# A change to a kernel

A Trainium2 kernel in Tile. Each change is traced through the code before it is run; then its result is given, and at the end why.

## The inputs

From the reference program:

~~~python
D_MODEL = 1024
BATCH = 1
SEQ = 128
DEPTH = 1
DEC_BATCH = 1
DEC_SEQ = 128
PAST_LEN = 128
GRID_W = 64
D_INNER = 2 * D_MODEL
HEAD_DIM = 64
N_HEADS = D_INNER // HEAD_DIM
N_GROUPS = 8
HEADS_PER_GROUP = N_HEADS // N_GROUPS
D_STATE = 128
SSM_CONV = 5
CHUNK = 128
D_XBC = D_INNER + 2 * N_GROUPS * D_STATE
D_CONF = D_MODEL
CONF_KERNEL = 31
N_EXPERTS = 32
TOP_K = 4
D_EXPERT = D_MODEL
SWIGLU_LIMIT = 7.0
SWIGLU_ALPHA = 1.702
D_IN_PROJ = D_INNER + D_XBC + 2 * N_HEADS + 2 * D_CONF + 2 * D_MODEL
EPS = 1e-6
kernel_name = "hybrid_ssd_conformer_moe_diffusion_step"
~~~

The reference program's inputs, by name, type and shape:

~~~text
x_prompt: float32 [1, 128, 1024]
x_sample: float32 [1, 128, 1024]
state_ssm: float32 [1, 1, 2, 32, 64, 128]
c: float32 [1, 1024]
c_ctx: float32 [1024]
w_ada: float32 [1, 1024, 6144]
b_ada: float32 [1, 6144]
norm_mix: float32 [1, 1024]
norm_ffn: float32 [1, 1024]
w_in: float32 [1, 1024, 10304]
ssm_conv_w: float32 [1, 5, 4096]
ssm_conv_b: float32 [1, 4096]
dt_bias: float32 [1, 2, 32]
a_log: float32 [1, 2, 32]
d_skip: float32 [1, 32]
ssm_norm_w: float32 [1, 2048]
w_ssd_out: float32 [1, 2048, 1024]
conf_dw_w: float32 [1, 31, 1024]
conf_dw_b: float32 [1, 1024]
conf_ln_w: float32 [1, 1024]
conf_ln_b: float32 [1, 1024]
w_conf_out: float32 [1, 1024, 1024]
b_conf_out: float32 [1, 1024]
b_gate: float32 [1, 2048]
w_o: float32 [1, 1024, 1024]
w_router: float32 [1, 1024, 32]
b_router: float32 [1, 32]
w_gu: float32 [1, 32, 1024, 2048]
b_gu: float32 [1, 32, 2048]
w_down: float32 [1, 32, 1024, 1024]
b_down: float32 [1, 32, 1024]
norm_final: float32 [1024]
~~~

## The kernel

This version passes the check below. Parts that the changes do not touch are left out, as marked.

~~~python
from contextlib import ExitStack
import numpy as np
import concourse.bass as bass
import concourse.tile as tile
from concourse import mybir
from concourse._compat import with_exitstack
F32 = mybir.dt.float32
F32R = mybir.dt.float32r
BF16 = mybir.dt.bfloat16
I32 = mybir.dt.int32
U32 = mybir.dt.uint32
AF = mybir.ActivationFunctionType
ALU = mybir.AluOpType
PSUM = bass.MemoryType.PSUM
ET = mybir.EngineType
ALL = [ET.PE, ET.DVE, ET.Activation, ET.Pool, ET.SP]
P = 128
D = 1024
KC = D // P
T = 256
NG = 8
NE = 32
TOPK = 4
CAP = 64
# ... lines 25 to 32 left out
REGS = 8
# ... lines 34 to 51 left out
NOUT = 144
@with_exitstack
def hybrid_step(ctx, tc, A):
    nc = tc.nc
    V, S, G, PE = nc.vector, nc.scalar, nc.gpsimd, nc.tensor
    con = ctx.enter_context(tc.tile_pool(name="con", bufs=1))
# ... lines 58 to 60 left out
    mixer = ctx.enter_context(ExitStack())
    mc = mixer.enter_context(tc.tile_pool(name="mc", bufs=1))
    gpool = mixer.enter_context(tc.tile_pool(name="gpool", bufs=1))
    weights = mixer.enter_context(ExitStack())
# ... lines 65 to 67 left out
    phase = weights.enter_context(ExitStack())
# ... lines 69 to 71 left out
    def bank(tag, name, bufs):
        return ps.tile([P, 512], F32, name=name, tag=tag, bufs=bufs)
    last_load = [None]
    def piece(pool, name, src, shape):
        t = pool.tile(shape, F32, name=name, tag="r")
        last_load[0] = nc.sync.dma_start(t, src)
        return t
    cT = s1.tile([P, KC, 2], F32, name="cT", tag="m40", bufs=2)
    nc.sync.dma_start(cT, A["c_pack"])
    xn = keep.tile([P, KC, T], F32, name="xn", tag="xn", bufs=1)
    S.dma_start(xn, A["x_pack"])
    prm = mc.tile([P, NPRM], F32, name="prm", tag="prm")
    S.dma_start(prm, A["prm"])
# ... lines 85 to 91 left out
    ada_w = A["w_ada"].rearrange("l (k p) n -> p (l k) n", p=P)
# ... lines 93 to 120 left out
    half = slice(0, 64), slice(64, P)
# ... lines 122 to 130 left out
    one = con.tile([P, 1], F32, name="one")
    V.memset(one, 1.0)
    b_gt = mc.tile([P, P], BF16, name="b_gt")
    V.tensor_scalar(b_gt, jp, 0.0, None, op0=ALU.is_gt)
    def fill(n, tag, bufs, after=None):
        t = bank(tag, f"fill{tag}{n}", bufs)
        with tc.issue_after(after.ins) if after else ExitStack():
            for _ in range(n):
                ins = PE.matmul(t.rearrange("p (a b) -> p a b", b=P), b_one, b_one.unsqueeze(1).to_broadcast([P, 4, P]),
                                start=True, stop=True, skip_group_check=True)
# ... lines 141 to 145 left out
    for i in range(4):
        r = slice(32 * i, 32 * i + 32)
# ... lines 148 to 155 left out
    def rstd_of(sums, scale, eps, name, n=2):
        v = wk.tile([P, n], F32, name=name + "v", tag="rv", bufs=2)
        V.tensor_scalar(v, sums, scale, eps, op0=ALU.mult, op1=ALU.add)
# ... lines 159 to 166 left out
    def col_sums(out, sq, k, last):
        for s in range(2):
            ins = PE.matmul(out[:, s:s + 1], sq[:, s * P:(s + 1) * P], one,
                            start=(k == 0 and s == 0), stop=last, skip_group_check=True)
        return ins
    th = s1.tile([P, KC, 2], F32, name="th", tag="m41", bufs=2)
    S.activation(th, cT, AF.Tanh, scale=0.5)
# ... lines 174 to 179 left out
    def ada_products(c, w, out, start, stop, r0=0):
        for r, part in enumerate(w, r0):
            for j in range(4):
                PE.matmul(out[32 * j:32 * j + 32, :], sc_[:, 4 * r + j, 6 - 2 * c:38 - 2 * c], part[:, j, :],
                          start=(start and r == 0), stop=(stop and r == 1), skip_group_check=True)
    def to_mod(rows, i, n, by):
        pc = bank("E", f"pc{i}", 1)
        for b in range(4):
            PE.matmul(pc[:, 2 * n * b:2 * n * (b + 1)], rows[:, b * P:(b + 1) * P], selp[:, 0:2 * n], start=True, stop=True)
        V.tensor_tensor(mod.rearrange("p (i b) s -> p i b s", b=4)[:, i:i + (n - 1) * by + 1:by],
                        pc[:, 0:8 * n].rearrange("p (b i s) -> p i b s", b=4, i=n),
                        col("b_ada", 0, 48).rearrange("p (i b) -> p i b", b=4)[:, i:i + (n - 1) * by + 1:by]
                        .unsqueeze(3).to_broadcast([P, n, 4, 2]), ALU.add)
    fill(20, "C", 2)
# ... lines 194 to 203 left out
    fill(8, "C", 2, bcast_rows(rb0, r0))
# ... lines 205 to 210 left out
    def modulate(h, pm, meanwhile=None):
# ... lines 212 to 216 left out
        ks = slice(4 * h, 4 * h + 4)
# ... lines 218 to 220 left out
        for k in range(4 * h, 4 * h + 4):
            for s in range(2):
                sl = slice(s * P, (s + 1) * P)
                (G if k % 4 == 2 else V).tensor_scalar(xn[:, k, sl], xn[:, k, sl], a1[:, k, s:s + 1], mod[:, k, s:s + 1], op0=ALU.mult, op1=ALU.add)
# ... lines 225 to 230 left out
    with tc.issue_after(last_load[0].ins):
        last_load[0] = nc.sync.dma_start(w_dt, A["w_dt"])
        nc.sync.dma_start(hcol, A["head_cols"])
# ... lines 234 to 238 left out
    def split(hi, lo, w, m, ks):
# ... lines 240 to 244 left out
        with tc.issue_after(last_act[0].ins) if m == P and ks.stop - ks.start < KC else ExitStack():
            S.copy(hi[:, ks, 0:m], w[:, ks])
        V.tensor_tensor(lo[:, ks, 0:m], w[:, ks], hi[:, ks, 0:m], ALU.subtract)
    def ahead(n):
        while len(staged) < n:
            w = next(blocks, None)
            if w is None:
                return
            m = w.shape[-1]
            pool = stg[nsplit[0] % len(stg)]
            hi = pool.tile([P, KC, P], F32R, name=f"wh{nsplit[0]}", tag="whi")
            lo = pool.tile([P, KC, P], F32R, name=f"wl{nsplit[0]}", tag="wlo")
            for ks in (slice(0, 4), slice(4, 8)) if nsplit[0] < NSPLIT else (slice(0, KC),):
                if ks.start:
                    late.append((hi, lo, w, m, ks))
                else:
                    split(hi, lo, w, m, ks)
            nsplit[0] += 1
            staged.append((hi, lo, m))
    def proj(out, hi_m, lo_m, first=True, last=True, late=False):
        ahead(1)
        hi, lo, n = staged.pop(0)
        ahead(AHEAD)
        order = [(w, m, k) for ks in ((range(KC - 2), range(KC - 2, KC)) if late else (range(KC),)) for w, m in ((hi, hi_m), (hi, lo_m), (lo, hi_m)) for k in ks]
        for i, (w, m, k) in enumerate(order):
            last_wo[0] = PE.matmul(out, w[:, k, 0:n], m[:, k, :], start=first and i == 0, stop=last and i == len(order) - 1,
                      skip_group_check=True)
    def proj_h(out):
        proj(out, hT[:, 0], hT[:, 1])
    def proj_halves(outs):
        ahead(len(outs))
        pm = bank("D", "pm1", 1)
        w = [load_ada(i) for i in (1, 3)]
        with tc.issue_after(last_load[0].ins):
            for i in range(2):
                last_load[0] = nc.sync.dma_start(first_in[i][:, 4:8], w_in[i][:, 4:8])
        def products(j, h, parts=range(3), ks=range(4)):
            (out, c0), (hi, lo, n) = outs[j], staged[0 if h else j]
            for i in parts:
                wt, m = ((hi, 0), (lo, 0), (hi, 1))[i]
                for k in (4 * h + k for k in ks):
                    PE.matmul(out[0:n, c0:c0 + T], wt[:, k, 0:n], hT[:, m, k, :], start=h + c0 + i == 0 and k == 0,
                              stop=h == 1 and i == 2 and k == KC - 1, skip_group_check=True)
        products(0, 0)
        ada_products(0, w[0], pm, True, False)
        products(1, 0)
        products(2, 0)
        ada_products(1, w[1], pm, False, True)
        products(3, 0, (0, 1))
        split(*late[0])
        modulate(1, pm, lambda: [products(3, 0, (2,)), products(4, 0)])
        for x in late[1:]:
            split(*x)
        for j in range(len(outs)):
            products(j, 1)
            staged.pop(0)
            ahead(AHEAD)
    w_in = A["w_in_pack"]
    w_cf = A["w_conf_out"].rearrange("l (k p) n -> p (l k) n", p=P)
    w_so = A["w_ssd_out"].rearrange("l (k p) n -> p (l k) n", p=P)
    w_o = A["w_o"].rearrange("l (k p) n -> p (l k) n", p=P)
    mx, nun, ready = [], [0], {}
    npc_ins, last_early = [None], [None]
    w_gu, w_dn = A["w_gu"], A["w_down"]
    def place(i, name, h):
        if i < NUNIT - 2:
            return mx[i + 1].tile([P, 4 * D], F32, name=name, tag="w")
        if i == NUNIT - 2:
            return ypool.tile([P, 4 * D], F32, name=name, tag="y")
        if h:
            return keep.tile([P, 2 * D], F32, name=f"{name}b", tag="xn", bufs=1)
        return mx[0].tile([P, 2 * D], F32, name=f"{name}a", tag="w")
    def load_unit(u, h):
        e, c = divmod(u, 6)
        src, k = (w_gu[0, e, 256 * c:256 * c + 256], 2) if c < 4 else (w_dn[0, e, 512 * (c - 4):512 * (c - 3)], 4)
        src = src.rearrange("(p k) n -> p k n", k=k)
        t = place(u % NUNIT, f"w{e}_{c}", h)
        if u % NUNIT == NUNIT - 1:
            k //= 2
            src = src[:, h * k:h * k + k]
# ... lines 325 to 331 stand in the diff
    def open_places(*sizes):
        for n in sizes:
            mx.append(ctx.enter_context(tc.tile_pool(name=f"mx{len(mx)}", bufs=1, side="right")))
    def early_pieces(n):
        with tc.issue_after(last_load[0].ins):
            for _ in range(n):
                u, h = early.pop(0)
                ready[u, h] = load_unit(u, h)
                last_early[0] = npc_ins[0]
    early = [(NUNIT - 1, 0), (0, 0), (NUNIT - 2, 0), (1, 0), (2, 0)]
    pieces = {}
    def load_pieces(n):
        for u in range(nun[0], min(n, 6 * NE)):
            for h in parts(u):
                pieces.setdefault(u // 6, []).extend(ready.pop((u, h), None) or load_unit(u, h))
        nun[0] = max(nun[0], n)
    first_in = []
    def weight_blocks():
        def load(name, src):
            w = piece(ring(), name, src, [P, KC, 256])
            return [w[:, :, i * P:(i + 1) * P] for i in range(2)]
        def load_in(i):
            if i < 2:
                with tc.issue_after(last_load[0].ins):
                    w = ring().tile([P, KC, 256], F32, name=f"win{i}", tag="r")
                    last_load[0] = nc.sync.dma_start(w[:, 0:4], w_in[i][:, 0:4])
                first_in.append(w)
                return [w[:, :, j * P:(j + 1) * P] for j in range(2)]
            with tc.issue_after(last_load[0].ins) if i < 4 else ExitStack():
                return load(f"win{i}", w_in[i])
        gp = []
        def gate_blocks(n):
            for _ in range(2 * n):
                if not gp:
                    gp.extend(load_in(32 + gp_n[0]))
                    gp_n[0] += 1
                yield gp.pop(0)
        gp_n = [0]
        yield w_dt
        for c in range(8):
            yield from load_in(c)
        for q in range(4):
            for i in range(6):
                yield from load_in(8 + 6 * q + i)
            yield from gate_blocks(GATES[q])
        yield from gate_blocks(8 - sum(GATES))
        for c in range(8):
            w = load(f"wso{c}", w_so[:, c // 4 * KC:(c // 4 + 1) * KC, c % 4 * 256:(c % 4 + 1) * 256])
            early_pieces({2: 1, 3: 1, 5: 1}.get(c, 0))
            yield from w
        for c in range(4):
            w = piece(ring(), f"wcf{c}", w_cf[:, c // 2 * 4:c // 2 * 4 + 4, c % 2 * 512:(c % 2 + 1) * 512], [P, 4, 512])
            w = w.rearrange("p k (i n) -> p i k n", n=P)
            yield w[:, 0:2]
            yield w[:, 2:4]
        for c in range(4):
            with tc.issue_after(last_early[0].ins) if c == 1 else ExitStack():
                w = load(f"wo{c}", w_o[:, :, c * 256:(c + 1) * 256])
            yield from w
    blocks = weight_blocks()
    cw = s1.tile([P, 192], F32, name="cw")
    V.tensor_scalar(cw, col("conv_w", 0, 192), 0.5, None, op0=ALU.mult)
    bg = mc.tile([P, 16], F32, name="bg")
    V.tensor_scalar(bg, col("b_gate", 0, 16), 0.5, None, op0=ALU.mult)
    pdt = bank("A", "pdt", 3)
    first_glu = [bank("A", f"pglu{j}", 3) for j in range(2)]
    with tc.manual_schedule(engines={mybir.EngineType.PE}):
        proj_halves([(pdt, 0)] + [(pg, c) for pg in first_glu for c in (0, T)])
    nega = s1.tile([64, 1], F32, name="nega")
    S.activation(nega, hcol[:, 1:2], AF.Exp)
    V.tensor_scalar(nega, nega, -1.0, None, op0=ALU.mult)
    x_ = s1.tile([64, T], F32, name="dtx", tag="cacc", bufs=2)
    S.activation(x_, pdt[0:64, 0:T], AF.Identity, bias=hcol[:, 0:1])
    u_ = s1.tile([64, T], F32, name="dtu", tag="cacc", bufs=2)
    V.scalar_tensor_tensor(u_, x_, -1.0, x_, op0=ALU.mult, op1=ALU.min)
    S.activation(u_, u_, AF.Exp)
    z_ = s1.tile([64, T], F32, name="dtz", tag="ctan", bufs=2)
# ... lines 409 to 449 left out
    def conv_load(c):
        buf = (gpool, ypool)[c % 2].tile([P, 2 * 8 * IMW + 1024], F32, name=f"im{c}", tag=("gs", "y")[c % 2])
        im = buf[:, 0:16 * IMW].rearrange("p (b w) -> p b w", b=16)
        src = dru[c].rearrange("(b c) (l w) -> (c l) b w", b=16, l=2)
        for h in range(4):
            nc.sync.dma_start(im[32 * h:32 * h + 32], src[:, :, h:h + IMW])
        return im, buf[:, 16 * IMW:]
    def conv_tile31(t, im, wst):
        with tc.issue_after(last_act[0].ins):
# ... lines 459 to 463 left out
        pc = bank("C", f"pcv{t}", 2)
        for h in range(2):
            for j in range(4):
                for b in range(4):
                    PE.matmul(pc[32 * b:32 * b + 32, h * NOUT:(h + 1) * NOUT], wst[:, 4 * h + b, j, :],
                              im[:, 8 * (t % 2) + 4 * h + b, 4 * j:4 * j + NOUT],
                              start=(j == 0), stop=(j == 3), skip_group_check=True)
            S.activation(cq[:, t, h, :], pc[:, h * NOUT:(h + 1) * NOUT], AF.Identity, bias=col("dw_b", 2 * t + h))
# ... lines 472 to 488 left out
    def glu(j):
# ... lines 490 to 492 left out
        else:
            pg = bank("A", f"pglu{j}", 3)
# ... lines 495 to 503 left out
        for r in range(2):
            o = SEG_IN + SEG[1 + r]
            sl = slice(P + 64 * r, P + 64 * r + 64)
            V.scalar_tensor_tensor(up[:, :, o:o + 32], t[:, sl].rearrange("p (n l) -> p l n", l=2), 1.0,
                                   pg[:, sl].rearrange("p (n l) -> p l n", l=2),
# ... lines 509 to 513 left out
    def zgate(j):
        pz = bank("A", f"pz{j}", 3)
# ... lines 516 to 519 left out
        S.activation(t, pz, AF.Tanh, scale=0.5)
# ... lines 521 to 524 left out
    def conv_tile(acc, i, src, t):
        src = src.rearrange("p (s l) -> p s l", s=2)
        S.activation(acc[:, i], src, AF.Identity, scale=cw[:, 64 + t:65 + t], bias=cw[:, 160 + t:161 + t])
        for k in (0, 1, 3, 4):
            o = k - 2
            a, b = max(0, -o), P - max(0, o)
            V.scalar_tensor_tensor(acc[:, i, :, a:b], src[:, :, a + o:b + o], cw[:, k * 32 + t:k * 32 + t + 1],
# ... lines 532 to 538 left out
    def xbc(g):
        out = []
        for name, tiles in (("xs", (2 * g, 2 * g + 1)), ("bc", (16 + g, 24 + g))):
            pp = bank("A", f"p{name}{g}", 3)
# ... lines 543 to 550 left out
    def ssd_group(g):
        xs, bc = ssd_in[g]
        h0 = s1.tile([P, 2, 256], F32, name=f"h0_{g}", tag="h0", bufs=2)
        with tc.issue_after(last_act[0].ins):
            S.dma_start(h0, A["state_pack"][g])
        ptx = bank("C", f"ptx{g}", 2)
# ... lines 557 to 562 left out
        pG = bank("C", f"pG{g}", 2)
# ... lines 564 to 579 left out
        py = bank("D", f"py{g}", 1)
# ... lines 581 to 584 left out
        for s in range(2):
# ... lines 586 to 592 left out
            for i, (d, l, w, m) in enumerate(((0, 1, 0, m4[0][:, 1]), (1, 0, 3, m4[1][:, 0]), (0, 1, 1, ac[0][:, 0]),
                                              (1, 0, 2, ac[1][:, 1]), (0, 0, 1, m4[0][:, 0]), (1, 1, 2, m4[1][:, 1]))):
                PE.matmul(psv[:, :, half[l]], r_half[:, w:w + 2].rearrange("p a k -> p (a k)"), m,
                          start=i == 0, stop=i == 5, skip_group_check=True)
# ... lines 597 to 601 left out
            for t in range(2):
                for hh in range(2):
                    h = 2 * t + hh
                    PE.matmul(pyv[64 * hh:64 * hh + 64, t, s, :], xt[:, s, h, :], pm[:, h, :],
                              start=not started, stop=False, skip_group_check=True)
# ... lines 607 to 614 left out
        pyo = bank("C", f"pyo{g}", 2)
# ... lines 616 to 622 left out
        for t in range(2):
            PE.matmul(pyv[:, t, 1, :], yo[:, 0, 2 * t:2 * t + 2, :], ident, start=False, stop=True, skip_group_check=True)
        yield
        pst = bank("C", f"pst{g}", 2)
# ... lines 627 to 632 left out
        S.dma_start(A["o_state"][g], sto)
# ... lines 634 to 656 left out
    def layer_norm():
# ... lines 658 to 660 left out
        cs = xc.rearrange("p k t -> p (k t)")[:, 0:8 * NOUT].rearrange("p (k t) -> p k t", k=4)
        parts = ((0, 64, 0), (P, 32, SEG[1]), (P + 64, 32, SEG[2]))
        add_tiles(cs, cu, False)
        ct = cs[:, 2:4].rearrange("p k t -> p (k t)")[:, 0:T]
        for t, n, a in parts:
            c0, c1 = (cs[:, i].rearrange("p (l n) -> p n l", l=2)[:, a:a + n] for i in range(2))
# ... lines 667 to 690 left out
        for k in range(0, KC, 2):
            two = xc[:, k:k + 2]
            V.tensor_tensor(two, two, rbl[:, None, 0:T].to_broadcast([P, 2, T]), ALU.mult)
            for i in (k, k + 1):
                S.activation(xc[:, i, :], xc[:, i, :], AF.Identity, scale=lnh[:, i:i + 1], bias=lnh[:, 8 + i:9 + i])
            S.activation(xt2[:, k:k + 2], two, AF.Tanh)
            V.scalar_tensor_tensor(two, xt2[:, k:k + 2], 1.0, two, op0=ALU.add, op1=ALU.mult)
            yield
    conv_q, ssd_q, ssd_in, loaded = [conv()], [], {}, {}
    def step(q, n):
# ... lines 701 to 706 left out
    def run(unit, steps=2):
        for _ in unit:
            step(ssd_q, steps)
    def ada_unit(i):
        c = i % 4
        out = bank("C", f"pm{i}", 2)
# ... lines 713 to 725 left out
    def split_bias():
        f = s1.tile([P, 512], F32, name="bf", tag="sto", bufs=1)
        nc.sync.dma_start(f, A["b_gu"][0].rearrange("e (q n) -> (e q) n", q=4))
# ... lines 729 to 734 left out
    for j in range(KC):
        if j == 6:
            with tc.issue_after(last_load[0].ins):
                split_bias()
        if j == 3:
            with tc.issue_after(last_load[0].ins):
                nc.sync.dma_start(w_cd, A["conv_pack"])
                nc.sync.dma_start(w_r, A["w_router"].rearrange("l (k p) e -> p (l k) e", p=P))
                nc.sync.dma_start(b_r, A["b_router"])
        for n, _ in enumerate(glu(j)):
            step(conv_q, 1)
            if n == 0 and j % 2 == 0 and j:
                loaded[j // 2 - 1] = conv_load(j // 2 - 1)
    def gates(j):
        pg = bank("A", f"pgt{j}", 3)
        for i in range(2):
            o = pg[:, i * T:(i + 1) * T]
            proj_h(o)
            S.activation(gt[:, j + i, :], o, AF.Tanh, scale=0.5, bias=bg[:, j + i:j + i + 1])
            yield
    gate_q = list(range(0, 16, 2))
    for g in range(NG):
        if g:
            ada[4 + g] = load_ada(4 + g)
        for n, _ in enumerate(xbc(g)):
            step(conv_q, 1)
            step(ssd_q, 2)
            if g == n == 0:
                loaded[3] = conv_load(3)
        if g == 0:
            step(conv_q, 1000)
# ... lines 766 to 781 left out
    step(ssd_q, 1000)
    phase.close()
    s2 = phase.enter_context(tc.tile_pool(name="s2", bufs=1))
    sc = phase.enter_context(ExitStack())
    s3 = sc.enter_context(tc.tile_pool(name="s3", bufs=1))
    chl = [pool.tile([P, 2, 4, T], F32R, name=f"chl{h}", tag="chl") for h, pool in enumerate((s3, s2))]
    sy = [phase.enter_context(ExitStack()) for _ in range(2)][::-1]
# ... lines 789 to 791 left out
    for h in range(4):
        sl, k = slice(4 * h, 4 * h + 4), slice(4 * (h % 2), 4 * (h % 2) + 4)
        hi, lo = (yhl[h // 2][:, i, k] for i in range(2))
        S.copy(hi, yT[:, sl])
        V.tensor_tensor(lo, yT[:, sl], hi, ALU.subtract)
# ... lines 797 to 803 left out
    pos = [bank("A", f"pso{j}", 3) if j < 6 else bank("B", f"pso{j}", 1) for j in range(0, KC, 2)]
    def ssd_out(hf):
        for j in range(KC):
            o = pos[j // 2][:, j % 2 * T:(j % 2 + 1) * T]
            proj(o, yhl[hf][:, 0], yhl[hf][:, 1], first=hf == 0 and j % 2 == 0, last=hf == 1)
# ... lines 809 to 818 left out
    step(ssd_q, 1000)
    xT = keep.tile([P, KC, T], F32, name="xT", tag="cu")
    S.dma_start(xT, A["x_pack"])
# ... lines 822 to 825 left out
    pcs = [bank("A", f"pcf{j}", 3) if j < 6 else bank("B", f"pcf{j}", 1) for j in range(0, KC, 2)]
    def proj_pair(j, hf):
# ... lines 828 to 830 left out
        for i in range(2):
            order = [(w, m, k) for w, m in ((hi, 0), (hi, 1), (lo, 0)) for k in range(4)]
            for a, (w, m, k) in enumerate(order):
                PE.matmul(pcs[j // 2][:, i * T:(i + 1) * T], w[:, 4 * i + k], chl[hf][:, m, k], start=hf + i + a == 0,
                          stop=hf == 1 and a == len(order) - 1, skip_group_check=True)
    for j in range(0, KC, 2):
        proj_pair(j, 0)
        for i in (j, j + 1):
            S.activation(gt[:, i], gt[:, i], AF.Identity, bias=col("b_conf", i))
            V.scalar_tensor_tensor(gt[:, i], gt[:, 8 + i], col("b_conf", i), gt[:, i], op0=ALU.mult, op1=ALU.add)
    sc.close()
    for j in range(KC):
        if j % 2 == 0:
            proj_pair(j, 1)
        o = pcs[j // 2][:, (j % 2) * T:(j % 2 + 1) * T]
# ... lines 846 to 863 left out
    PE.matmul(plr[0:2, 0:NE], one[0:1].to_broadcast([1, 2]), b_r, start=False, stop=True)
# ... lines 865 to 868 left out
    PE.matmul(plb[:, 0:2 * NE], one[0:2].to_broadcast([2, P]), lgr.rearrange("p s e -> p (s e)"), start=True, stop=True)
# ... lines 870 to 872 left out
    def shift_rows(i):
        pt = bank("A", f"psh{i}", 3)
# ... lines 875 to 877 left out
        with tc.issue_after(last_h2T.ins):
# ... lines 879 to 888 left out
    for j in range(KC):
        o = bank("A", f"pwo{j}", 3)[:, 0:T]
        with tc.issue_after(last_wo[0].ins) if j == 2 else ExitStack():
            proj(o, mhl[:, 0], mhl[:, 1], late=j < 2)
        for s in range(2):
            sl = slice(s * P, (s + 1) * P)
            V.scalar_tensor_tensor(xT[:, j, sl], o[:, sl], g1h[:, j, s:s + 1], xT[:, j, sl], op0=ALU.mult, op1=ALU.add)
        sq = mc.tile([P, T], F32, name=f"xsq{j}", tag="mj", bufs=2)
        last_sq = S.activation(sq, xT[:, j, :], AF.Square)
        for s in range(2):
            sl = slice(s * P, (s + 1) * P)
            if j < KC - 1:
                S.activation(h2T[:, j, sl], xT[:, j, sl], AF.Copy, scale=a2[:, j, s:s + 1])
            else:
                last_h2T = V.tensor_scalar(h2T[:, j, sl], xT[:, j, sl], a2[:, j, s:s + 1], None, op0=ALU.mult)
# ... lines 904 to 911 left out
        with tc.issue_after(stats.ins) if j == KC - 1 else ExitStack():
            for s in range(2):
                PE.matmul(plg[:, s * NE:(s + 1) * NE], h2T[:, j, s * P:(s + 1) * P], w_r[:, j, :],
                          start=(j == 0 and s == 0), stop=(j == KC - 1), skip_group_check=True)
    with tc.issue_after(stats.ins):
        pth = [by_token(1, "C", 2), by_token(3, "C", 2), by_token(5, "B", 1)]
# ... lines 918 to 922 left out
    for ins, engine in ((stats, ET.PE), (last_h2T, ET.DVE), (last_sq, ET.Activation), (r2_ins, ET.Pool), (npc_ins[0], ET.SP)):
        with tc.issue_after(ins.ins):
# ... lines 925 to 933 left out
    def sum_choices(out, x, by=None):
        eq, two = x[:, :, 0:4], x[:, :, 4:6]
        V.tensor_tensor(eq, iof[:, None, None, 0:NE].to_broadcast([P, 2, TOPK, NE]),
                        ix[:, :, 0:TOPK].unsqueeze(3).to_broadcast([P, 2, TOPK, NE]), ALU.is_equal)
        if by is not None:
            V.tensor_tensor(eq, eq, by.unsqueeze(3).to_broadcast([P, 2, TOPK, NE]), ALU.mult)
        V.tensor_tensor(two, eq[:, :, 0:2], eq[:, :, 2:4], ALU.add)
        return V.tensor_tensor(out, two[:, :, 0], two[:, :, 1], ALU.add)
# ... lines 942 to 950 left out
    fill(4, "A", 3, last_pth[0])
    shift_rows(1)
    with tc.issue_after(pp_ins.ins):
# ... lines 954 to 957 left out
    def combine():
# ... lines 959 to 962 left out
        for s in range(2):
            S.activation(pr[:, s], m8[:, s, 0:TOPK], AF.Exp, bias=ngm[:, s:s + 1], accum_out=tot[:, s:s + 1])
# ... lines 965 to 973 left out
    with tc.issue_after(g1_ins.ins):
# ... lines 975 to 982 left out
    def h2_tiles(q, after):
        sl = slice(q * T, (q + 1) * T)
        with tc.issue_after(after.ins):
            for s in range(2):
                V.scalar_tensor_tensor(h2[:, s, sl], pth[q][:, s], r2[:, s:s + 1], shift[:, s, sl], op0=ALU.mult, op1=ALU.add)
    for q, after in enumerate((last_sel, g1_ins, nmore_ins, nmore_ins)):
        h2_tiles(q, after)
    mixer.close()
    sm = ctx.enter_context(tc.tile_pool(name="sm", bufs=1))
    open_places(2)
    def add_gated(k, s, x):
        sl = slice(s * P, (s + 1) * P)
        V.scalar_tensor_tensor(xT[:, k, sl], x, fin[:, s, k:k + 1], xT[:, k, sl], op0=ALU.mult, op1=ALU.add)
    def add_tiles_gated(ks, pc):
        for i, k in enumerate(ks):
            for s in range(2):
                add_gated(k, s, pc[:, i * T + s * P:i * T + (s + 1) * P])
    def bias_products(spare):
        b_dn = con.tile([P, D // 4], F32, name="b_dn", tag="g1_0")
        S.dma_start(b_dn, A["b_down_pack"])
        pct = bank("E", "pct", 1)
        for q in range(4):
            for s in range(2):
                PE.matmul(pct[q * NE:(q + 1) * NE, s * P:(s + 1) * P], comb[:, s], ident, start=True, stop=True,
                          skip_group_check=True)
        cbT = spare[:, 0:2 * P].rearrange("e (s t) -> e s t", s=2)
        V.tensor_copy(cbT, pct[:, 0:2 * P].rearrange("e (s t) -> e s t", s=2))
        rows = [slice(k // 2 * NE, (k // 2 + 1) * NE) for k in range(KC)]
        return [(b_dn[r, k % 2 * P:(k % 2 + 1) * P], cbT[r]) for k, r in enumerate(rows)]
    def gather(g1, xg, n, name, qs=(0, 1)):
        for q in qs:
            step = 2 if n == CAP and q == 0 else 4
            for k0 in range(0, 4, step):
                pgx = bank("C", f"{name}p{q}{k0}", 2)
                for s in range(2):
                    for k in range(step):
                        c0 = (4 * q + k0 + k) // 2 * 256
                        PE.matmul(pgx[:, k * n:(k + 1) * n], h2[:, s, c0 + k % 2:c0 + 256:2], g1[:, s],
                                  start=(s == 0 and k == 0), stop=(s == 1), skip_group_check=True)
                (S.copy if q or step - k0 == 2 else V.tensor_copy)(
                    xg[:, 4 * q + k0:4 * q + k0 + step], pgx[:, 0:step * n].rearrange("p (k c) -> p k c", c=n))
    def up_banks(e, name):
        return [bank("B", f"{name}{i}", 1) if e % 2 and i else bank("A", f"{name}{i}", 3) for i in range(2)]
    def over_banks(name, n):
        return [bank(t, f"{name}{i}", b) for i, (t, b) in enumerate((("D", 1), ("C", 2), ("C", 2), ("E", 1))[0:n])]
    def expert_up(e, xg, w, banks, m, after=None, half_way=None, gate_first=False):
# ... lines 1029 to 1031 left out
        def rows(k, i):
            for q in range(nq):
                c0 = i * D + part[q] * wd
                PE.matmul(banks[i][m * q:m * q + m, 0:wd], xg[:, k, :], w[k][:, c0:c0 + wd],
                          start=(k == 0), stop=False, skip_group_check=True)
        def bias(i):
            for q in range(nq):
                c0 = i * D + part[q] * wd
                PE.matmul(banks[i][m * q:m * q + m, 0:wd], sel3[:, e:e + 1].to_broadcast([96, m]), b3[:, c0:c0 + wd],
                          start=False, stop=True, skip_group_check=True)
        together = KC - 2 if gate_first else KC
        for k in range(together):
            if half_way and k == KC // 2 - 1:
                half_way()
            with tc.issue_after(after.ins) if after else ExitStack():
                for i in range(2):
                    rows(k, i)
        for i in range(2):
            for k in range(together, KC):
                rows(k, i)
            bias(i)
        return banks
    def expert_act(banks, name, m, tag="gm", gate_first=False):
        wd = D * m // P
        gm = sm.tile([P, wd], F32, name=name + "gm", tag=tag, bufs=1)
        tg, um = (sm.tile([P, 512], F32, name=name + n, tag=t, bufs=1)[:, 0:wd] for n, t in (("tg", "aT"), ("um", "um")))
        V.tensor_scalar(gm, banks[0][:, 0:wd], 7.0, None, op0=ALU.min)
        S.activation(tg, gm, AF.Tanh, scale=0.851)
        if gate_first:
            V.scalar_tensor_tensor(gm, tg, 1.0, gm, op0=ALU.add, op1=ALU.mult)
        V.tensor_scalar(um, banks[1][:, 0:wd], 7.0, -7.0, op0=ALU.min, op1=ALU.max)
        if not gate_first:
            V.scalar_tensor_tensor(gm, tg, 1.0, gm, op0=ALU.add, op1=ALU.mult)
        last_act_ins[0] = V.scalar_tensor_tensor(gm, um, 1.0, gm, op0=ALU.add, op1=ALU.mult)
        return gm
    last_act_ins = [None]
    def slots_of(out, e, poss):
        for s in range(2):
            n, m = out[s].shape[1:]
            V.tensor_scalar(out[s], iof[:, None, 0:m].to_broadcast([P, n, m]), poss[s], half[:, s, e:e + 1],
                            op0=ALU.is_equal, op1=ALU.mult)
    def scatter_pair(e):
        sg = sm.tile([P, 2, 4, CAP], F32, name=f"sg{e}", tag="um", bufs=1)
        for i in range(2):
            slots_of([sg[:, s, 1:3] if i else sg[:, s, 0:4:3] for s in range(2)], e + i,
                     [pos[:, s, e + i:e + i + 1] for s in range(2)])
        pst = bank("E", f"pst{e}", 1)
        for s in range(2):
            for q in range(2):
                PE.transpose(pst[:, (2 * q + s) * P:(2 * q + s + 1) * P],
                             sg[:, s, 2 * q:2 * q + 2].rearrange("p a c -> p (a c)"), ident)
        sT[e] = sm.tile([P, 2, 2, P], F32, name=f"sT{e}", tag="sT", bufs=1)
        S.copy(sT[e], pst.rearrange("p (q s t) -> p q s t", s=2, q=2))
    def transposed(gm, name, m, tag="aT", bufs=1):
        wd = D * m // P
        n = wd // 4
        pat = bank("E", name + "pat", 1)[:, 0:wd]
        aT = sm.tile([P, 512], F32, name=name + "aT", tag=tag, bufs=bufs)[:, 0:wd]
        for i in range(4):
            for r in range(0, P, n):
                r = slice(r, r + n)
                if n == P:
                    PE.transpose(pat[:, i * n:(i + 1) * n], gm[:, i::4], ident)
                else:
                    PE.matmul(pat[r, i * n:(i + 1) * n], gm[r, i::4], ident[r, r], start=True, stop=True, skip_group_check=True)
        S.copy(aT, pat)
        return [aT[:, i * n + h * m:i * n + h * m + m] for h in range(2) for i in range(4)]
    def down_products(at, w, py, m, swap):
        nq = P // m
        wd = D // nq
        for k in range(KC):
            for q in range(nq):
                c0 = (q ^ swap) * wd
                last = PE.matmul(py[m * q:m * q + m, 0:wd], at[k], w[KC + k][:, c0:c0 + wd],
                                 start=(k == 0), stop=(k == KC - 1), skip_group_check=True)
        return last
    def keep_y(ys, py, swap, cols=slice(0, 512)):
# ... lines 1109 to 1124 stand in the diff
        xg = sm.tile([P, KC, 2 * CAP], F32, name=f"xg{e}", tag="xg", bufs=2)
        g1 = sm.tile([P, 2, 2, CAP], F32, name=f"g1_{e}", tag="g1", bufs=1)
        V.tensor_tensor(g1, iof[:, None, None, :].to_broadcast([P, 2, 2, CAP]),
                        pos[:, :, e:e + 2].unsqueeze(3).to_broadcast([P, 2, 2, CAP]), ALU.is_equal)
        gather(g1.rearrange("p s e c -> p s (e c)"), xg, 2 * CAP, f"xg{e}")
        for i in range(2):
            xgs[e + i] = xg[:, :, i * CAP:(i + 1) * CAP]
    def gather_first(e, qs=(0, 1)):
        if e:
            V.tensor_tensor(g1_0[:, :, e], iof[:, None, :].to_broadcast([P, 2, CAP]),
                            pos[:, :, e:e + 1].to_broadcast([P, 2, CAP]), ALU.is_equal)
        xgs[e] = xg0[:, :, e * CAP:(e + 1) * CAP]
        gather(g1_0[:, :, e], xgs[e], CAP, f"xg0{e}", qs)
    def overflow(e, w, more):
        over = sm.tile([P, 2], F32, name=f"over{e}", tag="over", bufs=1)
        V.tensor_scalar(over, pos[:, :, e], float(OVER - CAP), None, op0=ALU.add)
        with tc.If(more > 0, label=f"over{e}"):
            xo = sm.tile([P, P // OVER, D * OVER // P // P, OVER], F32, name=f"xo{e}", tag="xg", bufs=2)
            tc.mark_branch_hint_location(f"more{e}", "LikelyTaken", ALL)
            overflow_pass(e, w, over, f"r{e}", xo)
            with tc.If(more > 1, label=f"more{e}"):
                with tc.For_i(1, more, 1):
                    overflow_pass(e, w, over, f"q{e}", xo)
        if e < NE - 1:
            tc.mark_branch_hint_location(f"over{e + 1}", "LikelyTaken", ALL)
    def overflow_pass(e, w, over, n, xo):
        m, nq, wd = OVER, P // OVER, D * OVER // P
        V.tensor_scalar(over, over, -float(OVER), None, op0=ALU.add)
        gx = sm.tile([P, 2, m], F32, name=f"gx{n}", tag="g1", bufs=1)
        for s in range(2):
            V.tensor_scalar(gx[:, s], iof[:, 0:m], over[:, s:s + 1], None, op0=ALU.is_equal)
        px = bank("C", f"px{n}", 2)
        for s in range(2):
            for q in range(nq):
                PE.matmul(px[m * q:m * q + m, 0:wd], gx[:, s], h2[:, s, q * wd:(q + 1) * wd],
                          start=(s == 0), stop=(s == 1), skip_group_check=True)
        xs = sm.tile([P, wd], F32, name=f"xs{n}", tag="um", bufs=1)
        V.tensor_copy(xs, px[:, 0:wd])
        pxt = bank("C", f"pxt{n}", 2)
        for c in range(wd // P):
            PE.transpose(pxt[:, c * P:(c + 1) * P], xs[:, c::2], ident)
        S.copy(xo, pxt[:, 0:wd].rearrange("p (c q s) -> p q c s", q=nq, s=m))
        go = expert_act(expert_up(e, xo.rearrange("p q c s -> p (q c) s"), w, over_banks(f"{n}pgu", 2), m), n, m, tag="go")
        sg = sm.tile([P, 2, nq, m], F32, name=f"so{n}", tag="um", bufs=1)
        slots_of([sg[:, s] for s in range(2)], e, [over[:, s:s + 1] for s in range(2)])
        pst = bank("E", f"pso{n}", 1)
        for s in range(2):
            PE.transpose(pst[:, s * P:(s + 1) * P], sg[:, s].rearrange("p a c -> p (a c)"), ident)
        sT = sm.tile([P, 2, P], F32, name=f"sTo{n}", tag="g1", bufs=1)
        S.copy(sT, pst[:, 0:2 * P].rearrange("p (s t) -> p s t", s=2))
        yo = sm.tile([P, wd], F32, name=f"yo{n}", tag="um", bufs=1)
        py = bank("D", f"{n}py", 1)
        down_products(transposed(go, n, m), w, py, m, 0)
        S.copy(yo, py[:, 0:wd])
        pcs = over_banks(f"{n}pc", nq)
        for i in range(2):
            for c in (0, 64):
                for q in range(nq):
                    r = slice(m * q, m * q + m)
                    c0 = i * P + c
                    PE.matmul(pcs[q][c:c + 64, i * T:(i + 1) * T], yo[r, c0:c0 + 64], sT[r], start=True, stop=True)
        for q in range(nq):
            add_tiles_gated((2 * q, 2 * q + 1), pcs[q])
    xg0 = sm.tile([P, KC, 2 * CAP], F32, name="xg0", tag="xg", bufs=2)
    xgs, acts, ys, sT = {}, {}, {}, {}
    gather_first(0, (0,))
    def new_y(e):
        return [sm.tile([P, 512], F32, name=f"y{e}{q}", tag=f"y{q}", bufs=1) for q in range(2)]
    def down(e):
        if e % 2 == 0:
            ys[e] = new_y(e)
        gm, w = acts.pop(e)
        py = bank("D", f"e{e}py", 1)
        last = down_products(transposed(gm, f"e{e}", CAP), w, py, CAP, e % 2)
        if e < NE - 1:
            keep_y(ys[e - e % 2], py, e % 2)
        else:
            last_y.append(py)
        return last
    def up(e):
        return expert_up(e, xgs.pop(e), w, up_banks(e, f"e{e}pgu"), CAP, last,
                         (lambda: gather_first(0, (1,)), lambda: down(0))[e] if e < 2 else None, e == NE - 1)
    def add_pair(e):
        return add_out(pair_products(sT[e], ys[e]), f"e{e}")
    def expert(e):
        nonlocal w, last, mores
        w = pieces.setdefault(e, [])
        if e <= 1:
            load_pieces(6 * e + 6)
        if e % REGS == 0:
            _, mores = nc.values_load_multi_w_load_instructions(
                nmore[0:1, e:e + REGS], min_val=0, max_val=(T - CAP) // OVER,
                skip_runtime_bounds_check_because="a sum of that many comparisons")
        more = mores[e % REGS]
        if e == 0:
            with tc.issue_after(nmore_ins.ins):
                combine()
        if e == NE - 1:
            spare = place(6 * NE % NUNIT, "spare", 0)
            bias = bias_products(spare)
        if e > 1:
            last = down(e - 1)
            if e % 2:
# ... lines 1228 to 1233 stand in the diff
        if e == 0:
            gather_first(1)
        if e == 1:
            scatter_pair(e - 1)
        acts[e] = (expert_act(banks, f"e{e}", CAP, gate_first=e == NE - 1), w)
        if e % 2 == 0:
            if e:
                last = add_pair(e - 2)
# ... lines 1242 to 1249 stand in the diff
    def gates_by_slot(spare):
        for s in range(2):
            t = spare[:, 512 + 512 * s:1024 + 512 * s]
            for h in range(2):
                pt = bank("C", f"pgs{s}{h}", 2)
                for k in range(4):
                    PE.transpose(pt[:, k * P:(k + 1) * P], fin[:, s, 4 * h + k:4 * h + k + 1].to_broadcast([P, P]), ident)
                S.copy(t[own(1, h)], pt[own(1, h)])
            gslot.append(t)
    w = last = mores = None
    last_y = []
    for e in range(NE):
        with tc.manual_schedule(engines={mybir.EngineType.PE}):
            expert(e)
    def finale():
        down(NE - 1)
        py = last_y[0]
        sl = sT[NE - 2]
        t = place((6 * NE + 1) % NUNIT, "fin1", 0)
        yg = [t[:, 512 * s:512 * s + 512] for s in range(2)]
        xs, sq = {}, {}
        places = (t[:, 2 * D:], place((6 * NE + 2) % NUNIT, "fin2", 0))
        for s in range(2):
            for h in range(2):
                xs[s, h], sq[s, h] = (places[s][:, (2 * i + h) * 512:(2 * i + h + 1) * 512].rearrange("p (k t) -> p k t", t=P) for i in range(2))
        for s in range(2):
# ... lines 1276 to 1288 stand in the diff
                V.tensor_tensor(xs[s, h], pcs[s, h], xT[:, 4 * h:4 * h + 4, s * P:(s + 1) * P], ALU.add)
                S.activation(sq[s, h], xs[s, h], AF.Square)
        for s in range(2):
            for h in range(2):
                for k in range(4):
                    PE.matmul(ss[:, s * P:(s + 1) * P], one.to_broadcast([P, P]), sq[s, h][:, k],
                              start=(h == 0 and k == 0), stop=(h == 1 and k == 3), skip_group_check=True)
        for s in range(2):
            for h in range(2):
                V.tensor_tensor(xs[s, h], xs[s, h], fin[:, 2, 4 * h:4 * h + 4].unsqueeze(2).to_broadcast([P, 4, P]), ALU.mult)
            v = yg[0][:, s * P:(s + 1) * P]
            V.tensor_scalar(v, ss[:, s * P:(s + 1) * P], 1.0 / D, EPS, op0=ALU.mult, op1=ALU.add)
            G.tensor_tensor(v, v, mhalf[:, 0:1].to_broadcast([P, P]), ALU.pow)
            for h in range(2):
                V.tensor_tensor(xs[s, h], xs[s, h], v.unsqueeze(1).to_broadcast([P, 4, P]), ALU.mult)
                nc.sync.dma_start(A["o_tokens"][512 * h:512 * h + 512, s * P:(s + 1) * P].rearrange("(k p) t -> p k t", p=P), xs[s, h])
    with tc.manual_schedule(engines={mybir.EngineType.PE}):
        finale()
def layout(inputs):
    a = {k: np.asarray(v) for k, v in inputs.items()}
    def cols(v):
        return np.ascontiguousarray(v.reshape(-1, P).T)
    w_in = a["w_in"][0]
    xo, bo, co, go, ao = 2048, 4096, 5120, 6208, 8256
    order = []
    for c in range(8):
        order += [(go + P * c, P), (go + D + P * c, P)]
    for q in range(4):
        for part in (2 * q, None, 2 * q + 1):
            if part is None:
                order.append((512 * q, 512))
            else:
                order += [(xo + 256 * part, 256), (bo + P * part, P), (co + P * part, P)]
    order.append((ao, 2048))
    idx = np.concatenate([np.arange(o, o + n) for o, n in order])
    w_in_pack = w_in[:, idx].reshape(KC, P, -1, 256).transpose(2, 1, 0, 3)
    dw_b = np.repeat(a["conf_dw_b"].reshape(KC, 2, 64), 2, axis=2).reshape(-1, P).T
    prm = np.concatenate([
        cols(a["ssm_conv_w"]), cols(a["ssm_conv_b"]), dw_b,
        cols(a["conf_ln_w"]), cols(a["conf_ln_b"]), cols(a["b_conf_out"]), cols(a["b_gate"]),
        cols(a["ssm_norm_w"]), cols(a["norm_mix"]), cols(a["norm_ffn"]), cols(a["b_ada"]),
        cols(np.repeat(a["d_skip"].reshape(-1), 64)), cols(a["norm_final"])], axis=1)
    c_pack = np.zeros((P, KC, 2), np.float32)
    c_pack[:, :, 0] = cols(a["c_ctx"])
    c_pack[:, :, 1] = cols(a["c"])
    x = np.concatenate([a["x_prompt"][0], a["x_sample"][0]])
    x_pack = x.reshape(T, KC, P).transpose(2, 1, 0)
    st = a["state_ssm"][0, 0].reshape(2, NG, 256, P)
    state_pack = st.transpose(1, 3, 0, 2)
    taps = np.zeros((34, D), np.float32)
    taps[1:32] = a["conf_dw_w"].reshape(31, D)
    s_, l_, j_, f_ = np.meshgrid(np.arange(4), np.arange(2), np.arange(4), np.arange(2), indexing="ij")
    tap = 2 * (s_ + 4 * j_) - l_ - f_ + 1
    conv_pack = taps[tap + 1].reshape(4, 2, 4, 2, KC, 8, 16).transpose(0, 6, 1, 4, 5, 2, 3).reshape(P, KC, 64)
    ins = {
        "conv_pack": conv_pack,
        "c_pack": c_pack, "x_pack": x_pack, "prm": prm,
        "head_cols": np.stack([a["dt_bias"].reshape(-1), a["a_log"].reshape(-1)], axis=1),
        "w_dt": w_in[:, 6144:6208].reshape(KC, P, 64).transpose(1, 0, 2),
        "w_in_pack": w_in_pack, "state_pack": state_pack,
        "b_down_pack": a["b_down"][0].reshape(NE, 4, D // 4).transpose(1, 0, 2).reshape(P, D // 4),
    }
    for k in ("w_ada", "w_ssd_out", "w_conf_out", "w_o", "w_router", "b_router", "w_gu", "b_gu", "w_down"):
        ins[k] = a[k]
    return {k: np.ascontiguousarray(v) for k, v in ins.items()}
_OUTS = {"o_tokens": (D, T), "o_state": (NG, P, 512)}
def build(nc, ins):
    A = {k: nc.dram_tensor(f"in_{k}", v.shape, mybir.dt.from_np(v.dtype), kind="ExternalInput").ap()
         for k, v in ins.items()}
    for k, shape in _OUTS.items():
        A[k] = nc.dram_tensor(k, shape, F32, kind="ExternalOutput").ap()
    with tile.TileContext(nc, schedule_with_timeline_sim=True) as tc:
        hybrid_step(tc, A)
def kernel(**inputs):
    import concourse.bacc as _bacc
    from concourse.bass_utils import run_bass_kernel_spmd as _run
    ins = layout(inputs)
    nc = _bacc.Bacc("TRN2", target_bir_lowering=False, num_devices=1, dynamic_dma_scratch_size=DMA_SCRATCH)
# ... lines 1367 to 1373 left out
~~~

## The check

Each version is built for the chip and then run in the instruction-level simulator with its race detector on. The run must end, and the outputs must be finite and agree with the reference within bounds. A version can fail by a data race, a semaphore race, a deadlock, NaN or inf, wrong values, a read of memory that it has not written, or a refusal by the build. The simulator fills memory that was never written with NaN and refuses most reads of bytes that still belong to an earlier tile. Tile gives a tile its slot at its first write; tiles of one tag take their slots in the order in which the code first writes them, while other ready work may be reordered; a deadlock over slots is found when the kernel is built.

## Change 1, to the kernel above

~~~diff
--- before.py
+++ after.py
@@ -325,7 +325,8 @@
         t = t.rearrange("p (k n) -> p k n", k=k)
         step = k // 2 if e == NE - 1 and c > 3 else k
         for i in range(0, k, step):
-            npc_ins[0] = nc.sync.dma_start(t[:, i:i + step], src[:, i:i + step])
+            for r in (slice(0, 112), slice(112, 119), slice(119, P)) if (e, c) == (28, 1) else (slice(0, P),):
+                npc_ins[0] = nc.sync.dma_start(t[r, i:i + step], src[r, i:i + step])
         return [t[:, i] for i in range(k)]
     def parts(u):
         return range(2 if u % NUNIT == NUNIT - 1 else 1)
@@ -1109,16 +1110,22 @@
         for q in range(2):
             r = slice(CAP * q, CAP * (q + 1))
             (V.tensor_copy if q else S.copy)(ys[q ^ swap][r, cols], py[r, cols])
-    def add_out(products, name, tags="CCCC", more=None, after=None):
+    def add_out(products, name):
         for j in range(0, KC, 2):
-            pc = bank(tags[j // 2], f"{name}pc{j}", 3 if tags[j // 2] == "A" else 2)
+            pc = bank("C", f"{name}pc{j}", 2)
             for i in range(2):
-                ins = PE.matmul(pc[:, i * T:(i + 1) * T], *products[j + i], start=True, stop=not more)
-                if more:
-                    ins = PE.matmul(pc[:, i * T:(i + 1) * T], *more[j + i], start=False, stop=True)
-            with tc.issue_after(after.ins) if after else ExitStack():
-                add_tiles_gated((j, j + 1), pc)
+                ins = PE.matmul(pc[:, i * T:(i + 1) * T], *products[j + i], start=True, stop=True)
+            add_tiles_gated((j, j + 1), pc)
         return ins
+    def add_two(one, two, c, tag, bufs, after=None):
+        pcs = [bank(tag, f"papc{c}{h}", bufs) for h in range(2)]
+        for x in (one, two):
+            for i in range(2):
+                for h in range(2):
+                    PE.matmul(pcs[h][:, i * T:(i + 1) * T], *x[c + i + 4 * h], start=x is one and i == 0, stop=x is two, skip_group_check=True)
+        with tc.issue_after(after.ins) if after else ExitStack():
+            for h in range(2):
+                add_tiles_gated((c + 4 * h, c + 4 * h + 1), pcs[h])
     def pair_products(sT, ys):
         return [(ys[k // 4][:, k % 4 * P:(k % 4 + 1) * P], sT[:, k // 4]) for k in range(KC)]
     def gather_slots(e):
@@ -1228,6 +1235,8 @@
                 scatter_pair(e - 1)
             if e == NE - 1:
                 gates_by_slot(spare)
+                first = [(ys[e - 1][k // 4][own(0, k // 4), k % 4 * P:(k % 4 + 1) * P], sT[e - 1][own(0, k // 4), k // 4]) for k in range(KC)]
+                add_two(bias, first, 0, "C", 2)
             load_pieces(6 * e + NUNIT)
         overflow(e, w, more)
         banks = up(e)
@@ -1242,8 +1251,7 @@
         elif e < NE - 1:
             gather_slots(e + 1)
         else:
-            first = [(ys[e - 1][k // 4][own(0, k // 4), k % 4 * P:(k % 4 + 1) * P], sT[e - 1][own(0, k // 4), k // 4]) for k in range(KC)]
-            add_out(bias, "pa", "CCAA", first, last_act_ins[0])
+            add_two(bias, first, 2, "A", 3, last_act_ins[0])
     def own(i, h):
         return slice(CAP, P) if i ^ h else slice(0, CAP)
     gslot = []
@@ -1276,13 +1284,14 @@
             V.tensor_tensor(yg[s], py, gslot[s], ALU.mult)
         pcs = {}
         for s in range(2):
+            pc = [bank("CA"[s], f"pcl{s}{h}", 3 if s else 2) for h in range(2)]
+            for k in range(4):
+                for h in range(2):
+                    r = own(1, h)
+                    PE.matmul(pc[h][:, k * P:(k + 1) * P], yg[s][r, k * P:(k + 1) * P], sl[r, h, s], start=True, stop=True,
+                              skip_group_check=True)
             for h in range(2):
-                pc = bank("CA"[s], f"pcl{s}{h}", 3 if s else 2)
-                r = own(1, h)
-                for k in range(4):
-                    PE.matmul(pc[:, k * P:(k + 1) * P], yg[s][r, k * P:(k + 1) * P], sl[r, h, s], start=True, stop=True,
-                              skip_group_check=True)
-                pcs[s, h] = pc.rearrange("p (k t) -> p k t", t=P)
+                pcs[s, h] = pc[h].rearrange("p (k t) -> p k t", t=P)
         ss = bank("E", "ssl", 1)
         for s in range(2):
             for h in range(2):
~~~

### Trace

1. Inventory, in diff order.
- `load_unit`: for `(e, c) == (28, 1)` the sync-queue load is split into partition rows 0:112, 112:119 and 119:128. `npc_ins[0]` keeps the last piece.
- `add_out` loses `tags`, `more` and `after`, and always uses tag C with 2 buffers.
- New `add_two`: two banks `papc{c}0` and `papc{c}1`, the bias products followed by the `first` products, then gated adds into `xT`.
- `expert(31)`: `first` is built after `gates_by_slot(spare)`, and `add_two(bias, first, 0, "C", 2)` runs there, before `overflow` and `up`.
- The last branch of `expert(31)` now calls `add_two(bias, first, 2, "A", 3, last_act_ins[0])`.
- `finale`: both `pcl{s}{h}` banks of one `s` are requested together and the matmuls alternate over `h`.

2. Does the split load write every byte? u = 28*6+1 = 169 and c = 1, so k = 2, or k = 1 per half if 169 falls on the last place. `step` equals k because e is not 31, so `range(0, k, step)` makes one trip. The rows 112 + 7 + 9 make 128, without gap or overlap, and `t[r, ...]` and `src[r, ...]` use the same r. A DMA may start at partition 112 or 119, and dim 0 stays the partition dimension. HWDGE uses k = 7 or 9 engines for the small pieces, while the sequencer supplies the rest of the 16 increments. All three pieces are accesses of tile t, so Tile gives its readers waits on each one. Only full completion counts are waited for, so unordered completion of the three is harmless. The descriptor counts are far below 65,535.

3. Other users of `npc_ins[0]`: `last_early[0]` and the `issue_after` tuple belong to early units and the mixer. Unit 169 is loaded long after those, so the three pieces change no edge there.

4. Do callers of `add_out` still match? `add_pair` calls `add_out(pair_products(...), f"e{e}")`, two arguments. Each half is `start=True, stop=True`. The second start clears the bits of the bank but not its data, and nothing accumulates on the first half. `ins` is still returned.

5. Accumulation in `add_two`, c = 0. The PE order under `manual_schedule` is:
- one, i=0: bank h0 columns 0:256 with k=0, start; bank h1 columns 0:256 with k=4, start.
- one, i=1: h0 columns 256:512 with k=1, no start; h1 with k=5, no start.
- two: k=0, 4, 1, 5, no start, stop.
Could the i=1 write add to stale data? The i=0 start writes 128 partitions and clears the whole 2 KiB bank over four quadrants; the PSUM page of the Trainium skill states this zero region. Columns 256:512 are therefore clear and get overwritten. The i=0 sums keep their bits because no second start follows, so `first` adds to both halves. `x is one` compares two distinct lists. For c = 2 the same run uses k = 2, 6, 3, 7.

6. Coverage of the output: c = 0 adds tiles (0,1) and (4,5), and c = 2 adds (2,3) and (6,7). Each of the eight tiles is added once, with `pc[:, i*T + s*P : ...]` matching column block i.

7. Row tiles: can different ones write one bank at once? Bias rows are `k // 2 * NE`. For c = 0, h0 uses rows 0:32 and then `first` rows 0:64; h1 uses 64:96 and then 64:128. For c = 2, h0 uses 32:64 then 0:64, and h1 uses 96:128 then 64:128. Within each phase a bank sees one row tile only; the alternating tiles 0 and 64 go to separate banks. At the change of phase the 64-row tile contains the rows of the 32-row tile, so these are not disjoint tiles of one mode. The removed code issued the same pair on one bank even closer together; now a matmul to the other bank lies between. The rows also overlap in the array, which gives no concurrent disjoint pair.

8. Are `ys[30]` and `sT[30]` written before the moved read? `last = down(e - 1)` with e = 31 calls `new_y(30)` and `keep_y(ys[30], py, 0)`. With swap 0, y0 rows 0:64 and y1 rows 64:128 are written. `own(0, 0)` is 0:64 and `own(0, 1)` is 64:128, exactly those. `scatter_pair(30)` runs under `if e % 2` just before, filling `sT[30]` whole; its slots put expert 30 at a=0 (q=0, rows 0:64) and a=3 (q=1, rows 64:128), which matches.

9. `bias` and `spare`: `bias_products(spare)` runs at the start of `expert(31)`; cbT is in columns 0:256. `gates_by_slot` writes columns from 512 to 1536. No overlap. `own` and `gates_by_slot` are defined before the loop that calls `expert`. `first` is local to the same call as its second use.

10. Slots of tag C, two buffers. `pgs00` to `pgs11` rotate, each freed by `S.copy`. `papc00` and `papc01` then take both slots, first written in order h0, h1. Their release needs Vector adds, which depend on these matmuls, `fin` and `xT` only; no `after` is given. The next C user is `overflow`, or `pcl00` in `finale`, and neither feeds those adds. No cycle.

11. Slots of tag A, three buffers. Expert 30 takes two, expert 31 one (its other bank is B). `papc20` and `papc21` reuse the two that `expert_act(30)` has read. Their adds are held behind `last_act_ins[0]`, set by `expert_act(31)` before this call, whose inputs are the finished `up(31)` banks. `pcl10` can take expert 31's A bank; `pcl11` waits for the adds of one papc bank. Those adds do not need anything in `finale`, so the wait ends.

12. `overflow(31)` now follows four `xT` tile adds instead of preceding them. It adds into `xT` too; Tile orders accesses to that tile, and only float rounding order changes. The If block needs C banks, freed by Vector before it.

13. `finale`: for h = 0 rows 64:128, for h = 1 rows 0:64. `down(31)` with swap 1 puts columns 512:1024 in rows 0:64, so `own(1, h)` is right. Each bank has one row tile, and the two alternating tiles write different banks. Every matmul is a start to its own 128 columns; clearing bits keeps earlier data. `pc[h]` is stored under `pcs[s, h]` before it is read. C and A each supply two banks at once.

14. Weighing. Space in SBUF does not grow; no new SBUF tile appears. The riskiest new access is the i=1 bias matmul without start; it is closed by `start=x is one and i == 0` on the same bank, which clears all its columns. Next is the early read of `ys[30]`, closed by `down(e - 1)` and `scatter_pair(e - 1)` ahead of it. `NUNIT` and the `ps` pool lines are not printed, but no place or bank count changes. The forecast is a pass.

Verdict before the run: it passes the check (chance of passing: 86 in 100).

### Result

The version passed the check. It also gave the right result on a Trainium2 chip.

## Why change 1 passed

A near version failed with a data race:

~~~text
PsumBankConflict: PSUM bank conflict (core 0): PE WRITE(papc0_22490) and the earlier PE WRITE(papc0_22490) both use PSUM bank 0, partitions 0-31, and nothing orders them: the earlier instruction is PE instruction #6031 and engine PE is only synchronized with PE instructions through #6026. PSUM collision: two Tensor Engine matmuls from different row tiles (stationary operands at SBUF partitions 0 and 64, tiling mode 32x128) write the same PSUM bank quadrant (partitions 0-127 and 0-127) without ordering. The PE array runs different row tiles of one tiling mode concurrently; on trn2 this is NRT error 1004 (PSUM_COLLISION) at 4 or more fp32 columns per matmul and silently wrong sums at 1-2 colum [cut]
~~~

From that version to this one (the hunks that bear on the fault; one other is left out):

~~~diff
--- before.py
+++ after.py
@@ -1117,12 +1118,13 @@
             add_tiles_gated((j, j + 1), pc)
         return ins
-    def add_two(one, two, cs, tag, bufs, after=None):
-        for c in cs:
-            pc = bank(tag, f"papc{c}", bufs)
-            for x in (one, two):
-                for i in range(2):
-                    PE.matmul(pc[:, i * T:(i + 1) * T], *x[c + 4 * i], start=x is one, stop=x is two, skip_group_check=True)
-            with tc.issue_after(after.ins) if after else ExitStack():
-                add_tiles_gated((c, c + 4), pc)
+    def add_two(one, two, c, tag, bufs, after=None):
+        pcs = [bank(tag, f"papc{c}{h}", bufs) for h in range(2)]
+        for x in (one, two):
+            for i in range(2):
+                for h in range(2):
+                    PE.matmul(pcs[h][:, i * T:(i + 1) * T], *x[c + i + 4 * h], start=x is one and i == 0, stop=x is two, skip_group_check=True)
+        with tc.issue_after(after.ins) if after else ExitStack():
+            for h in range(2):
+                add_tiles_gated((c + 4 * h, c + 4 * h + 1), pcs[h])
     def pair_products(sT, ys):
         return [(ys[k // 4][:, k % 4 * P:(k % 4 + 1) * P], sT[:, k // 4]) for k in range(KC)]
@@ -1235,5 +1237,5 @@
                 gates_by_slot(spare)
                 first = [(ys[e - 1][k // 4][own(0, k // 4), k % 4 * P:(k % 4 + 1) * P], sT[e - 1][own(0, k // 4), k // 4]) for k in range(KC)]
-                add_two(bias, first, (0, 1), "C", 2)
+                add_two(bias, first, 0, "C", 2)
             load_pieces(6 * e + NUNIT)
         overflow(e, w, more)
@@ -1250,5 +1252,5 @@
             gather_slots(e + 1)
         else:
-            add_two(bias, first, (2, 3), "A", 3, last_act_ins[0])
+            add_two(bias, first, 2, "A", 3, last_act_ins[0])
     def own(i, h):
         return slice(CAP, P) if i ^ h else slice(0, CAP)
~~~

The weak place is `add_two`, where products from different row tiles could meet in one bank. Bias rows are `k // 2 * NE`, 32 rows each, and `first` uses rows 0:64 for k below 4 and 64:128 above. The passing code gives each h its own bank, `pcs[h]`, fed by `x[c + i + 4 * h]`. With c = 0, bank h0 sees bias rows 0:32 twice, then rows 0:64 twice; bank h1 sees 64:96, then 64:128. With c = 2 the bias rows are 32:64 and 96:128.

The near version wrote `x[c + 4 * i]` for both i into one `pc`. For c = 0 those are bias rows 0:32 and 64:96. The message names `papc0`, partitions 0 and 64, mode 32x128, which fits that pair. The deciding rule stands in the message and the PSUM page of the Trainium skill: different row tiles of one mode must not write one bank and quadrant without ordering.

That version also used `start=x is one` for both i. The second start clears the bank's bits, so `first` for i = 0 would overwrite the bias sum. The page supports this; the message does not report it, and the effect was not run. Here `x is one and i == 0` avoids it. The removed `add_out` finished each half before the next start.

The trace in hindsight. The forecast was right. Step 7 decided it: it listed the row ranges of every bank and found one row tile per phase in each, with the alternating tiles 0 and 64 in separate banks. Step 5 closed the accumulation by following the single start per bank. Step 7's view of the change from a 32-row to a 64-row tile in one bank rested on reasoning about overlapping rows; the chip run gave the right result with it. The slot orders of steps 10 and 11 are settled by the build, and the reads of `ys[30]` and `sT[30]` in step 8 by the pass.

To carry over. When matmuls with fewer than 128 contraction rows are regrouped into shared PSUM banks, list for each bank the start partition and row count of every stationary operand and the quadrants it writes, and check that no two different row tiles of one mode write the same quadrant of the bank unordered. In the same list, check that no second start in the same bank and quadrant falls between a partial sum and the product that must add to it.
